# A change to a kernel

A Trainium2 kernel in raw Bass. Each change is traced through the code before it is run; then its result is given, and at the end why.

## The inputs

From the reference program:

~~~python
D_MODEL = 1024
BATCH = 1
SEQ = 256
DEPTH = 2
NORM_EPS = 1e-6
D_FF = 256 * ((8 * D_MODEL // 3 + 255) // 256)
CHUNK = 64
MIX_W = D_MODEL
M_DH = 64
M_W = MIX_W // 4
M_HEADS = M_W // M_DH
R_DH = 64
R_W = MIX_W // 4
R_HEADS = R_W // R_DH
ROPE_BASE = 10000.0
G_DH = 128
G_W = MIX_W - M_W - R_W
G_HEADS = G_W // G_DH
CONV_K = 4
IN_SIZES = (M_W, M_W, M_W, M_W, M_HEADS, M_HEADS,
            R_W, R_W, R_W, R_W,
            G_W, G_W, G_W, G_W, G_HEADS, G_HEADS)
IN_W = sum(IN_SIZES)
D_MIX = D_MODEL
GLA_HEADS = 4
GLA_WIDTH = D_MIX // 2
GLA_DV = GLA_WIDTH // GLA_HEADS
GLA_DK = GLA_DV // 2
GLA_GATE_RANK = 16
GLA_GATE_NORMALIZER = 16.0
SGU_WIDTH = D_MIX - GLA_WIDTH
SGU_GROUPS = 4
SGU_GROUP_DIM = SGU_WIDTH // SGU_GROUPS
SGU_WINDOW = 128
COL_Q = GLA_HEADS * GLA_DK
COL_K = GLA_HEADS * GLA_DK
COL_V = GLA_WIDTH
COL_R = GLA_WIDTH
COL_A = GLA_GATE_RANK
COL_SU = SGU_WIDTH
COL_SV = SGU_WIDTH
PEER_HEADS = 8
PEER_NKEYS = 128
PEER_TOPK = 16
PEER_DQ = 256
def setup_inputs(seed=0):
    out = dict(first_inputs(seed))
    for name, value in second_inputs(seed + 1).items():
        if name != "x":
            out[name + "_2"] = value
    return out
def setup_inputs(seed=0):
    import zlib
    import numpy as np
    out = dict(_drawn_inputs(seed))
    spreads = {}
    factors = {'m_i_bias': 64.0,
     'm_out_norm': 4.452,
     'r_out_norm': 4.469,
     'g_out_norm': 3.413,
     'ffn2_norm': 3.595,
     'b_gate_2': 4.482,
     'gla_norm_g_2': 7.229,
     'sgu_ln_g_2': 7.656,
     'sgu_ln_b_2': 18.335,
     'sgu_b_2': 17.37}
    for name, (base, spread) in spreads.items():
        noise = np.random.default_rng([zlib.crc32(name.encode()), seed]).standard_normal(out[name].shape)
        drawn = base * np.exp(spread * noise) if base else spread * noise
        out[name] = __import__('jax').numpy.asarray(drawn.astype(out[name].dtype))
    for name, factor in factors.items():
        out[name] = (out[name] * factor).astype(out[name].dtype)
    return out
~~~

## The kernel

This version passes the check below. Parts that the changes do not touch are left out, as marked.

~~~python
from contextlib import ExitStack
import numpy as np
import concourse.bass as bass
from concourse import mybir
F32 = mybir.dt.float32
U32 = mybir.dt.uint32
F32R = mybir.dt.float32r
F16 = mybir.dt.float16
ALU = mybir.AluOpType
ACT = mybir.ActivationFunctionType
AX_X = mybir.AxisListType.X
P = 128
D = 1024
T = 256
NB = T // P
DC = D // P
DEPTH = 2
D_FF = 2816
FT = D_FF // P
SBUF_BASE = 16512
RING = 3
SPLIT = 3
NKEYS = 128
TOPK = 16
PH = 8
HK = PH * TOPK
# ... lines 27 to 31 left out
UNITS_BODY = 12
U_FIRST = 92
POOL_LOWS = 18
EXP_AT = (19, 39, 76)
ZEROED = 16
# ... lines 37 to 43 stand in the diff
C_RET, C_COS, C_SIN, C_N1 = 0, 1024, 1088, 1152
P_FFN1, P_MIX, P_FFN2, P_Y, P_CONV = 0, 8, 16, 24, 32
# ... lines 46 to 50 left out
Q_TOK = Q_K1 + 256
Q_N = Q_TOK + 1
# ... lines 53 to 78 left out
    for part, stages in parts:
# ... lines 80 to 86 left out
def build_program(nc, x, stream, consts, consts1, levels, p1, p2, swt, wa, wgu, rows1, rows2, rows3, out):
    ctx = ExitStack()
    with ctx:
        def sem(name):
            return ctx.enter_context(nc.semaphore(name))
# ... lines 92 to 100 stand in the diff
        wsp = at("wsp", place, [P, SPLIT, 2, 1024], F32R)
        place += 4 * SPLIT * 2048
# ... lines 103 to 121 stand in the diff
        topi = at("topi", place + 1024, [P, 2 * PH, TOPK], U32)
        posi = at("posi", place + 3072, [P, PH, TOPK], U32)
# ... lines 124 to 127 left out
        pr2 = at("pr2", place, [P, DEPTH, Q_N])
        place += -(-4 * DEPTH * Q_N // 32) * 32
        st = at("st", place, [P, 32])
        moments = st[:, 24:28].rearrange("p (b s) -> p b s", b=NB)
        gmx = at("gmx", place + 128, [P, PH])
# ... lines 133 to 136 left out
        back = (back0, back1, back23[:, 0, :], back23[:, 1, :])
        assert SBUF_BASE + place + 1248 + 1024 <= nc.sbuf_usable_end and SBUF_BASE >= nc.sbuf_base
        W = [ctx.enter_context(nc.psum_tensor(f"work{i}", [P, 512], F32)) for i in range(4)]
        ACC = [ctx.enter_context(nc.psum_tensor(f"acc{i}", [P, 512], F32)) for i in range(4)]
        ident = cst[:, C_ID:C_ID + 128]
# ... lines 142 to 144 left out
        used = [0]
# ... lines 146 to 232 left out
        used[0] = mark
# ... lines 234 to 249 left out
        sq2 = area(512)
# ... lines 251 to 258 stand in the diff
        slot_loaded = [sem(f"slot_loaded{i}") for i in range(RING)]
        unit_done = sem("unit_done")
# ... lines 261 to 274 left out
        h_back = sem("h_back")
# ... lines 276 to 281 stand in the diff
        zeroed = sem("zeroed")
        scattered = sem("scattered")
        oh_equal = sem("oh_equal")
# ... lines 285 to 291 stand in the diff
        high_done = sem("high_done")
# ... lines 293 to 296 left out
        act_low = sem("act_low")
# ... lines 298 to 301 left out
        def ev(name):
            if name not in named:
                named[name] = sem(name)
            return named[name]
# ... lines 306 to 309 left out
        class Group:
            def __init__(self, part, name):
                self.k, self.j, self.u = BASE[part, name]
            def bank(self, q):
                return W[(self.k + q) % 4]
            def claim(self, pe, q, it=0):
                n = (self.k + q) // 4
                if n > 0:
                    pe.wait_ge(bank_free[(self.k + q) % 4], n + it)
            def ready(self, eng, q):
                eng.wait_ge(job_done, self.j + q + 1)
            def ready_unit(self, eng, i, it=0):
                eng.wait_ge(unit_done, self.u + i + 1 + it)
            def free(self, ins, q):
                ins.then_inc(bank_free[(self.k + q) % 4], 1)
            def freed(self, eng, q, it=0):
                eng.wait_ge(bank_free[(self.k + q) % 4], (self.k + q) // 4 + 1 + it)
            def unit(self, pe, i, it=0):
                n = self.u + i
                pe.wait_ge(low_done, n + 1 + it)
                return wsp[:, n % SPLIT, :, :]
        class Pairs(Group):
            def bank(self, c):
                return W[(self.k + c // 2) % 4][:, T * (c % 2):T * (c % 2) + T]
            def both(self, c):
                return W[(self.k + c // 2) % 4][:, :]
            def free(self, ins, c, n=1):
# ... lines 337 to 344 stand in the diff
            def __call__(self, ins):
# ... lines 346 to 348 left out
        class Splitter:
            def __init__(self, eng, high):
                self.eng, self.high, self.next = eng, high, 0
            def one(self, n, it=0, body=6):
                src, dst = ring[:, n % RING, :], wsp[:, n % SPLIT, :, :]
                if self.high:
                    self.eng.wait_ge(slot_loaded[n % RING], 16 * (n // RING + 1) + (16 * body // RING) * it)
                    if n >= SPLIT:
                        self.eng.wait_ge(unit_done, n - SPLIT + 1 + body * it)
                    self.eng.activation(dst[:, 0, :], src, ACT.Copy).then_inc(high_done, 1)
                else:
                    self.eng.wait_ge(high_done, n + 1 + body * it)
                    self.eng.tensor_tensor(dst[:, 1, :], src, dst[:, 0, :].bitcast(F32), ALU.subtract)\
                        .then_inc(low_done, 1)
            def upto(self, n):
                while self.next <= min(n, UNITS - 1):
                    self.one(self.next)
                    self.next += 1
# ... lines 367 to 381 left out
        def _(sp):
            sp.dma_start(h[:, 0, :], x[0:P, :]).then_inc(x_in[0], 16)
            sp.dma_start(h[:, 1, :], x[P:T, :]).then_inc(x_in[1], 16)
            sp.dma_start(cst[:, :], consts).then_inc(first_in, 16)
            sp.dma_start(pr1[:, :, :], p1.rearrange("l p n -> p l n")).then_inc(first_in, 16)
            for n in range(RING):
                sp.dma_start(ring[:, n, :], stream[n]).then_inc(slot_loaded[n], 16)
            def load(n, it=0, body=0):
                sp.wait_ge(low_done, n - RING + 1 + body * it)
                sp.dma_start(ring[:, n % RING, :], stream[bass.ds(it * body + n, 1)].rearrange("a p n -> p (a n)"))\
                  .then_inc(slot_loaded[n % RING], 16)
            def loads(a, b):
                rounds = (b - a) // RING
                if rounds > 1:
# ... lines 396 to 398 left out
                    a += RING * rounds
                for n in range(a, min(b, UNITS)):
# ... lines 401 to 415 stand in the diff
                U, U2, V = (Group(f"peer{l}", name) for name in ("U", "U2", "V"))
# ... lines 417 to 423 left out
                for q in range(full * UNITS_BODY, NKEYS - 2):
                    load(U.u + ahead + q)
                    if q < U_FIRST:
                        act_out(U, l, q, q)
# ... lines 428 to 434 stand in the diff
                for q in range(NKEYS - 2, NKEYS):
                    act_out(U2, l, q, q - U_FIRST)
                sp.wait_ge(unit_done, V.u)
                second_back(l, 2)
                second_back(l, 3)
# ... lines 440 to 446 stand in the diff
                with sp.Fori(0, full) as it:
                    for q in range(UNITS_BODY):
# ... lines 449 to 455 left out
            for b in range(NB):
                sp.wait_ge(ev("out_ready"), b + 1)
                sp.dma_start(out[P * b:P * b + P, :], h[:, b, :]).then_inc(stored, 16)
            sp.wait_ge(stored, 16 * NB)
        served = [0]
        def serve(pool, a, times=1):
            for _ in range(times):
                served[0] += 1
                pool.wait_ge(ev("square_ready"), served[0])
                pool.tensor_tensor(a, a, mhalf.broadcast_to(a.shape), ALU.pow).then_inc(ev("rsqrt_ready"), 1)
# ... lines 466 to 486 left out
        def _(pool):
            def load_rows(a, b):
                pool.dma_start(rows[:, 0:a.shape[0]], a.partition_broadcast(P)).then_inc(rows_in, 16)
                pool.dma_start(rows[:, 1024:1024 + b.shape[0]], b.partition_broadcast(P)).then_inc(rows_in, 16)
# ... lines 491 to 512 left out
            for l in range(DEPTH):
# ... lines 514 to 538 left out
                pool.dma_start(saved, h).then_inc(h_saved, 16)
                pool.wait_ge(h_saved, 16 * (l + 1))
                U = Group(f"peer{l}", "U")
                first = U.u + 3
                pool.wait_ge(low_done, first)
                with pool.Fori(0, POOL_LOWS // RING) as it:
                    for n in range(first, first + RING):
                        pool.wait_ge(high_done, n + 1 + RING * it)
# ... lines 547 to 553 stand in the diff
                        pool.wait_ge(scattered, ROUND * (PH * l + i))
                    for n in range(TOPK * i, TOPK * i + TOPK):
# ... lines 556 to 568 stand in the diff
        def _(pe):
            PARTS = ((0, 0), (0, 1), (1, 0))
            def busy_bank(G, q, n):
                G.claim(pe, q)
                for _ in range(n):
                    pe.matmul(G.bank(q)[:, :], lhsT=xsp[:, 0, 6, 0:128],
                              rhs=xcs[:, 4, :, :].rearrange("p s t -> p (s t)"), start=True, stop=True)
            def product_unit(G, i, out_, it=0, x=None):
                w = G.unit(pe, i, it)
                for c in range(DC):
                    if x is not None:
# ... lines 580 to 583 left out
                mm.then_inc(unit_done, 1)
            def wide_unit(G, i, out_, it=0, x=None):
# ... lines 586 to 593 left out
                mm.then_inc(unit_done, 1)
            def norm_xT(part, src, first, second, busy, between=None):
                G = Pairs(part, "xT")
                for q in range(4):
                    G.claim(pe, q)
                for _ in range(busy):
                    pe.matmul(G.both(6), lhsT=xsp[:, 0, 6, 0:128], rhs=xcs[:, 4, :, :].rearrange("p s t -> p (s t)"),
                              start=True, stop=True)
                for c in range(DC):
                    if c == 0:
                        pe.wait_ge(ev(first[0]), first[1])
                    elif c == DC // 2 and first[0] == "xs_ready":
                        pe.wait_ge(ev(first[0]), first[1] + 1)
                    pe.transpose(G.bank(c)[:, 0:128], src[:, 0, 128 * c:128 * c + 128], ident)
                if between is not None:
                    acc_claim(pe, between)
                    for _ in range(6):
                        pe.matmul(ACC[0][:, :], lhsT=xsp[:, 0, 6, 0:128],
                                  rhs=xcs[:, 4, :, :].rearrange("p s t -> p (s t)"), start=True, stop=True)
                for c in range(DC):
                    if c == 0:
                        pe.wait_ge(ev(second[0]), second[1])
                    elif c == DC // 2 and second[0] == "xs_ready":
# ... lines 617 to 632 left out
            def down_unit(G, i, act, first, last, it=0):
                w = G.unit(pe, i, it)
                for b in range(NB):
                    order = [(m, n) for n in range(2) for m in range(3)] if last else [(m, n) for m in range(3) for n in range(2)]
                    for m, n in order:
                        pa, pw = PARTS[m]
                        mm = pe.matmul(ACC[2 * b + n][:, :], lhsT=act[:, pa, 128 * b:128 * b + 128],
                                       rhs=w[:, pw, 512 * n:512 * n + 512],
                                       start=(first and m == 0), stop=(last and m == 2))
                        if last and m == 2 and n == 0:
                            mm.then_inc(ev("half_block"), 1)
                    if last and b == 0:
                        mm.then_inc(ev("first_block"), 1)
                mm.then_inc(unit_done, 1)
# ... lines 647 to 1087 left out
            def peer(part, l):
# ... lines 1089 to 1119 left out
                pe.wait_ge(ev("sel_ready"), 3 * (l + 1))
# ... lines 1121 to 1124 left out
                U2 = Group(part, "U2")
                for q in range(U_FIRST, NKEYS):
                    U2.claim(pe, q - U_FIRST)
                    product_unit(U2, q - U_FIRST, U2.bank(q - U_FIRST)[:, 0:T])
                    for g in range(groups_behind(q - 1), groups_behind(q)):
# ... lines 1130 to 1133 left out
                        slot = oh[:, g % OH_SLOTS]
# ... lines 1135 to 1138 left out
                        mm.then_inc(g_done, 1)
                G = Group(part, "V")
                pe.wait_ge(g_moved, GROUPS * (l + 1))
# ... lines 1142 to 1148 stand in the diff
                    for q in range(6):
# ... lines 1150 to 1155 stand in the diff
                mix1(f"mix1{l}", l)
                ffn(f"ffn2{l}", 3 * l + 3, (2 * l + 1) * FT)
# ... lines 1158 to 1161 left out
        def _(act):
            step = Chain(act, act_step)
            split = Splitter(act, True)
            def xsp_highs(part, name, gain, first=0, n=DC, dst=xsp):
                G = Group(part, name)
                for q in range(n):
                    c = first + q
                    G.ready(act, q)
                    act.activation(dst[:, 0, c, :], G.bank(q)[:, 0:T], ACT.Copy,
                                   scale=1.0 if gain is None else gain[:, c:c + 1]).then_inc(xsp_high, 1)
# ... lines 1172 to 1218 left out
                def gate(t, it=0):
                    G.freed(act, 2 * t, it)
                    if tiles + t >= 2:
                        act.wait_ge(prod_done, tiles + t - 1 + 2 * it)
                    act.activation(sil[:, t % 2, :], gsum[:, t % 2, :], ACT.Silu).then_inc(silu_done, 1)
# ... lines 1224 to 1481 left out
            def peer(part, l):
# ... lines 1483 to 1491 left out
                for q in range(4):
                    G.ready(act, q)
                    G.free(act.activation(sc1[:, 512 * q:512 * q + 512], G.bank(q)[:, :], ACT.Copy), q)
                G, U2 = Group(part, "U"), Group(part, "U2")
# ... lines 1496 to 1510 stand in the diff
                exponentials(0, selv[:, 0, 2, 0:HK // 2])
# ... lines 1512 to 1514 left out
                exponentials(2, selv[:, 1, 2, :])
                activate_all(EXP_AT[2], U_FIRST)
# ... lines 1517 to 1554 stand in the diff
            for l in range(DEPTH):
                ffn(f"ffn1{l}", l, P_FFN1, f"ffn2{l - 1}" if l else None, 2 * l * FT)
# ... lines 1557 to 1564 left out
        def _(dve):
            step = Chain(dve, dve_step)
            ts, tt, stt = dve.tensor_scalar, dve.tensor_tensor, dve.scalar_tensor_tensor
# ... lines 1568 to 1605 left out
            def rms(part, gain):
                rms_scale()
                for b in range(NB):
                    scaled()
                    for n in range(2):
                        s = slice(512 * n, 512 * n + 512)
                        ts(xs[:, b, s], h[:, b, s], st[:, 2 + b:3 + b], None, ALU.mult).then_inc(ev("xs_ready"), 1)
# ... lines 1613 to 1620 left out
                    dve.wait_ge(first_in, 32)
# ... lines 1622 to 1634 stand in the diff
                    hs = h[:, b, 512 * n:512 * n + 512]
# ... lines 1636 to 1643 left out
            def add_to_h(part, last, scale_acc, scale_h):
                add_block(0, last, scale_acc, scale_h)
                add_block(1, last, scale_acc, scale_h)
                h_added(dve, part)
            def ffn(part, l, gain, tiles):
# ... lines 1649 to 1665 left out
                def low(t, it=0):
                    dve.wait_ge(prod_done, tiles + t + 1 + 2 * it)
                    dve.wait_ge(act_high, tiles + t + 1 + 2 * it)
                    tt(hsp[:, t % 2, 1, :], prod[:, t % 2, :], hsp[:, t % 2, 0, :].bitcast(F32), ALU.subtract)\
                        .then_inc(act_low, 1)
# ... lines 1671 to 1686 left out
                gate_sum(FT - 1)
                split.upto(G.u + 3 * FT - 1)
# ... lines 1689 to 1695 stand in the diff
                    summed[0] += 1
                    dve.wait_ge(ev("head_sums"), summed[0])
                    ts(ss[:, b, :], ss[:, b, :], 1.0 / d, eps, ALU.mult, ALU.add).then_inc(ev("square_ready"), 1)
# ... lines 1699 to 1707 left out
            def mix1(part, l):
# ... lines 1709 to 1953 left out
                for b in range(NB):
                    summed[0] += 1
                    dve.wait_ge(ev("head_sums"), summed[0])
                    ts(ssq[:, b, :], ssq[:, b, :], 1.0 / 128, EPS1, ALU.mult, ALU.add).then_inc(ev("square_ready"), 1)
# ... lines 1958 to 1967 left out
                ins.then_inc(ev("y_ready"), 1)
# ... lines 1969 to 1975 stand in the diff
                for b in range(NB):
# ... lines 1977 to 1991 left out
                if part is None:
                    dve.memset(st[:, 31:32], 0.0).then_inc(side_free, 1)
# ... lines 1994 to 2018 left out
            def mix2(part, l):
# ... lines 2020 to 2108 left out
                dve.memset(st[:, 31:32], 0.0).then_inc(rows_free, 1)
# ... lines 2110 to 2125 left out
                dve.memset(st[:, 30:31], 0.0).then_inc(ev("y_ready"), 1)
# ... lines 2127 to 2133 stand in the diff
                step(dve.match_replace(tmp, vals[:, 0:8], src, LOWEST))
# ... lines 2135 to 2138 left out
            def peer(part, l):
                split.upto(Group(part, "tt").u + 1)
                x_lows(part, None)
                U = Group(part, "U")
# ... lines 2143 to 2183 left out
                def less_the_first(b, first, n):
                    g3 = by_head(b, first, n)
# ... lines 2186 to 2188 left out
                def gates_of(b, first, n):
                    exps[0] += 1
                    g3 = by_head(b, first, n)
# ... lines 2192 to 2199 stand in the diff
                    step(ts(spots[:, k], selv[:, 0, 0, k], 256.0, pr2[:, l, Q_TOK:Q_TOK + 1], ALU.mult, ALU.add))
# ... lines 2201 to 2212 left out
                dve.wait_ge(low_done, split.next)
# ... lines 2214 to 2219 left out
                dve.memset(st[:, 31:32], 0.0).then_inc(acc_free, 1)
# ... lines 2221 to 2251 left out
                for m in range(2):
# ... lines 2253 to 2258 stand in the diff
                S = Group(part, "selT")
# ... lines 2260 to 2267 left out
                def one_hot(g):
                    n = GROUPS * l + g
                    if g >= OH_SLOTS:
                        dve.wait_ge(g_done, n - OH_SLOTS + 1)
                    slot = oh[:, g % OH_SLOTS]
# ... lines 2273 to 2275 left out
                def gate_parts(g):
                    n = GROUPS * l + g
                    dve.wait_ge(oh_equal, n + 1)
                    slot = oh[:, g % OH_SLOTS]
# ... lines 2280 to 2289 left out
                U2 = Group(part, "U2")
# ... lines 2291 to 2302 stand in the diff
                gate(1)
# ... lines 2304 to 2307 left out
                for q in range(NKEYS - 4, NKEYS):
# ... lines 2309 to 2320 stand in the diff
                    low(j)
# ... lines 2322 to 2328 stand in the diff
            for l in range(DEPTH):
# ... lines 2330 to 2376 left out
    first = {n: u for n, (_, _, u) in BASE.items()}
    def put(part, name, a, i=0, step=1):
# ... lines 2379 to 2399 left out
        for name, at, n in (("ttk", 0, 4), ("ttv", 4, 4), ("ttq0", 8, 2), ("ttq1", 10, 2), ("ttm0", 12, 2), ("ttm1", 14, 2)):
# ... lines 2401 to 2404 left out
        for at, name in ((P_FFN1, "ffn1_norm"), (P_MIX, "mix_norm"), (P_FFN2, "ffn2_norm")):
# ... lines 2406 to 2411 left out
        gates = np.concatenate([s[4], s[5], s[14], s[15]], 1)
# ... lines 2413 to 2433 left out
    rows2 = np.stack([np.stack([v["ln_in_g_2"], v["ln_in_b_2"]])] +
                     [np.stack([v[f"ln{n}_g_2"][l], v[f"ln{n}_b_2"][l]]) for l in range(DEPTH) for n in (1, 2)])
# ... lines 2436 to 2452 left out
~~~

## The check

Each version is built for the chip and then run in the instruction-level simulator with its race detector on. The run must end, and the outputs must be finite and agree with the reference within bounds. A version can fail by a data race, a semaphore race, a deadlock, NaN or inf, wrong values, a read of memory that it has not written, or a refusal by the build. The simulator fills memory that was never written with NaN and refuses most reads of bytes that still belong to an earlier tile.

## Change 1, to the kernel above

~~~diff
--- before.py
+++ after.py
@@ -37,7 +37,20 @@
 RESTORE_AT = 40
 OH_SLOTS = 3
 GATE_SCALE = 2.0 ** 15
-GROUPS = P // 4
+FETCHED = 64
+TD = T - FETCHED
+KEPT = TD - P
+GROUPS = KEPT // 4
+HALF_K = TOPK // 2
+ROWS = PH * HALF_K
+SLOTS = 7
+ROUNDS = ROWS // SLOTS
+BY_POOL = (1, 3, 5)
+BATCH = 16
+BATCHES = ROWS // BATCH
+SEGMENTS = ((0, 2, 1), (2, 4, 2), (4, 6, 3), (6, 9, 4))
+ROW_AT = (1, 2, 4, 6, 7, 9, 11)
+USES = [len(range(s, ROWS, SLOTS)) for s in range(SLOTS)]
 ROUND = 16 * TOPK
 C_ID, C_TRI, C_ONE, C_IOTA = 0, 128, 256, 384
 C_N = C_IOTA + 128
@@ -92,9 +105,22 @@
         def at(name, place, shape, dt=F32):
             t = nc.alloc_sbuf_tensor_at(name, shape, dt, offset=SBUF_BASE + place)
             return t[tuple(slice(0, n) for n in shape)]
-        arena = at("arena", 0, [P, NKEYS * T])
+        arena = at("arena", 0, [P, NKEYS * TD])
         ysp = at("ysp", 0, [P, 2, 4, T], F32R)
         scratch = at("scratch", 0, [P, NKEYS * T])
+        place = 4 * NKEYS * TD
+        fetched = at("fetched", place, [P, SLOTS, D])
+        place += 4 * SLOTS * D
+        acts = at("acts", place, [P, 4, P])
+        place += 16 * P
+        gidx = at("gidx", place, [P, 2, HK], U32)
+        place += 8 * HK
+        fgate = at("fgate", place, [P, HK])
+        place += 4 * HK
+        coef = at("coef", place, [P, ROWS])
+        place += 4 * ROWS
+        assert place <= 4 * NKEYS * T
+        packed = fetched[:, 0, :]
         place = 4 * NKEYS * T
         ring = at("ring", place, [P, RING, 1024])
         place += 4 * RING * 1024
@@ -103,19 +129,22 @@
         xcs = at("xsp", place, [P, DC, 2, T], F32R)
         xsp = xcs.rearrange("p c s t -> p s c t")
         back23 = at("back23", place, [P, 2, T])
+        row_total = at("row_total", place + 2048, [P, D])
+        row_total2 = at("row_total2", place + 2048 + 4 * D, [P, D])
+        fold = at("fold", place + 2048 + 8 * D, [P, 192])
         place += 16384
         h = at("h", place, [P, NB, D])
         sc1 = at("scores", place, [P, 2048])
         rows = at("rows_sb", place + 8192, [P, 2048])
         oh = at("one_hots", place, [P, OH_SLOTS, 3, 2, NKEYS, 2], F16)
         selT = at("selT", place + 8192 + 4 * 1280, [P, 4, P], F16)
-        acts = at("acts", place + 8192 + 4 * 1536, [P, 4, P])
         hits = at("hits", place + 8192 + 4 * 768, [P, 2048], F16)
         topf2 = at("topf2", place + 8192 + 4 * 1792, [P, 2 * PH, TOPK, 2], F16)
         cst = at("cst", place + 16384, [P, C_N])
         iota2 = at("iota2", place + 16384 + 4 * C_TRI, [P, NKEYS, 2], F16)
         place += 16384 + 4 * C_N
         hsp = at("hsp", place, [P, 2, 2, T], F32R)
+        gsp = at("gsp", place, [P, 2, TD, 2], F32R)
         spots = at("spots", place + 2048, [P, HK], U32)
         back1 = at("back1", place + 4096, [P, T])
         topv = at("topv", place, [P, 2 * PH, TOPK])
@@ -251,8 +280,9 @@
         ssq2 = area(NB, 4)
         bst = area(NB, 6)
         bag = area(NB, 2)
+        assert used[0] <= NKEYS * TD
         qT = arena[:, 0:16 * T].rearrange("p (a t) -> p a t", a=16)
-        gates = arena[:, :].rearrange("p (j t) -> p j t", j=NKEYS)[:, :, P:T]
+        gates = arena[:, :].rearrange("p (j t) -> p j t", j=NKEYS)[:, :, P:TD]
         selv = rows[:, 0:3 * 2 * HK].rearrange("p (b s k) -> p b s k", b=NB, s=3)
         cand = rows[:, 768:1792].rearrange("p (h n) -> p h n", h=PH // 2)
         cand2 = rows[:, 1792:2048]
@@ -276,6 +306,7 @@
         saved = nc.dram_tensor("h_saved_dram", (P, NB, D), F32, kind="Internal").ap()
         second_dram = [nc.dram_tensor(f"second_dram{l}", (NKEYS * P * T, 1), F32, kind="Internal").ap() for l in range(DEPTH)]
         second_rows = [d.rearrange("(j p t) o -> j p (t o)", j=NKEYS, p=P) for d in second_dram]
+        value_rows = stream.rearrange("n p d -> (n p) d")
         row_dram = [nc.dram_tensor(f"row_dram{l}", (4, T), F32, kind="Internal").ap() for l in range(DEPTH)]
         rows_out = sem("rows_out")
         bm_in = sem("bm_in")
@@ -285,7 +316,15 @@
         oh_ready = sem("oh_ready")
         g_done = sem("g_done")
         g_moved = sem("g_moved")
-        acts_out = sem("acts_out")
+        rows_moved = sem("rows_moved")
+        gates_moved = sem("gates_moved")
+        row_in = [sem(f"row_in{i}") for i in range(SLOTS)]
+        elem_in = sem("elem_in")
+        totals_clear = sem("totals_clear")
+        row_scaled = sem("row_scaled")
+        used_dve = sem("used_dve")
+        used_pool = sem("used_pool")
+        packed_out = sem("packed_out")
         acts_slot = [sem(f"acts_slot{i}") for i in range(4)]
         back_in = [sem(f"back_in{i}") for i in range(4)]
         gated = sem("gated")
@@ -337,8 +376,11 @@
                 ins.then_inc(bank_free[(self.k + c // 2) % 4], n)
             def freed(self, eng, c):
                 eng.wait_ge(bank_free[(self.k + c // 2) % 4], (self.k + c // 2) // 4 + 1 + c % 2)
-        def spills(slot):
-            return len([j for j in range(U_FIRST, NKEYS) if j % 4 == slot])
+        SPILLS = NKEYS // 4
+        def by_dve(m):
+            return len([n for n in range(m) if n % SLOTS not in BY_POOL])
+        def by_pool(m):
+            return len([n for n in range(m) if n % SLOTS in BY_POOL])
         class Chain:
             def __init__(self, eng, semaphore):
                 self.eng, self.sem, self.n = eng, semaphore, 0
@@ -401,15 +443,12 @@
                     load(n)
             def act_out(U, l, j, q, it=0):
                 U.freed(sp, q, (UNITS_BODY // 4) * it)
-                if j < U_FIRST:
-                    sp.dma_start(second_rows[l][bass.ds(it * UNITS_BODY + j, 1)][:, :, P:T].rearrange("a p t -> p (a t)"),
-                                 arena[:, bass.ds(it * (UNITS_BODY * T) + j * T + P, P)]).then_inc(acts_out, 16)
-                else:
-                    sp.dma_start(second_rows[l][j][:, P:T], acts[:, j % 4, :]).then_inc(acts_slot[j % 4], 16)
+                sp.dma_start(second_rows[l][bass.ds(it * UNITS_BODY + j, 1)][:, :, P:T].rearrange("a p t -> p (a t)"),
+                             acts[:, j % 4, :]).then_inc(acts_slot[j % 4], 16)
             def second_back(l, j, it=0):
                 if j >= 4:
                     sp.wait_ge(gated, NKEYS * l + j - 3 + it * UNITS_BODY)
-                sp.dma_start(back[j % 4], second_rows[l][bass.ds(it * UNITS_BODY + j, 1)].rearrange("a p t -> p (a t)"))\
+                sp.dma_start(back[j % 4][:, 0:TD], second_rows[l][bass.ds(it * UNITS_BODY + j, 1)][:, :, 0:TD].rearrange("a p t -> p (a t)"))\
                   .then_inc(back_in[j % 4], 16)
             at_unit = RING
             for l in range(DEPTH):
@@ -428,7 +467,8 @@
                     else:
                         act_out(U2, l, q, q - U_FIRST)
                     if q == NKEYS - 6:
-                        sp.wait_ge(acts_out, 16 * U_FIRST * (l + 1))
+                        for s in range(4):
+                            sp.wait_ge(acts_slot[s], 16 * (SPILLS * l + 1))
                         sp.wait_ge(scattered, ROUND * PH * (l + 1))
                         second_back(l, 0)
                         second_back(l, 1)
@@ -440,7 +480,7 @@
                 load(U.u + ahead + NKEYS - 2)
                 load(U.u + ahead + NKEYS - 1)
                 for s in range(4):
-                    sp.wait_ge(acts_slot[s], 16 * (l + 1) * spills(s))
+                    sp.wait_ge(acts_slot[s], 16 * SPILLS * (l + 1))
                 for j in range(4, 7):
                     second_back(l, j)
                 full = (NKEYS - 7) // UNITS_BODY
@@ -547,7 +587,33 @@
                         dst = wsp[:, n % SPLIT, :, :]
                         pool.tensor_tensor(dst[:, 1, :], ring[:, n % RING, :], dst[:, 0, :].bitcast(F32), ALU.subtract)                            .then_inc(low_done, 1)
                 pool.wait_ge(zeroed, 16 * ZEROED * (l + 1))
+                def low_halves(a):
+                    return a.rearrange("p (h k) -> p h k", h=PH)[:, :, 0:HALF_K]
+                def high_halves(a):
+                    return a.rearrange("p (h k) -> p h k", h=PH)[:, :, HALF_K:TOPK]
+                def place_of(m):
+                    return TOPK * (m // HALF_K) + m % HALF_K
+                def fetch(m):
+                    r, k = m % SLOTS, place_of(m)
+                    if m >= SLOTS:
+                        if r in BY_POOL:
+                            pool.wait_ge(used_pool, by_pool(ROWS) * l + by_pool(m - SLOTS + 1))
+                        else:
+                            pool.wait_ge(used_dve, by_dve(ROWS) * l + by_dve(m - SLOTS + 1))
+                    pool.indirect_dma_start(out=fetched[:, r, :], out_offset=None, in_=value_rows,
+                                            in_offset=bass.IndirectOffsetOnAxis(gidx[:, 0, k:k + 1], 0))\
+                        .then_inc(row_in[r], 16)
+                def fetch_act(m):
+                    k = place_of(m)
+                    pool.indirect_dma_start(out=coef[:, m:m + 1], out_offset=None, in_=second_dram[l],
+                                            in_offset=bass.IndirectOffsetOnAxis(gidx[:, 1, k:k + 1], 0))\
+                        .then_inc(elem_in, 16)
                 for i in range(PH):
+                    if i == PH - 1:
+                        pool.wait_ge(ev("sel_ready"), 3 * (l + 1))
+                        for w in range(2):
+                            pool.dma_start(low_halves(gidx[0:64, w, :]), high_halves(gidx[64:P, w, :])).then_inc(rows_moved, 16)
+                        pool.dma_start(low_halves(fgate[0:64, :]), high_halves(fgate[64:P, :])).then_inc(gates_moved, 16)
                     if i % (PH // 2) == 0:
                         pool.wait_ge(ev("sel_ready"), 3 * l + i // (PH // 2) + 1)
                     if PH * l + i:
@@ -556,13 +622,41 @@
                         pool.indirect_dma_start(out=second_dram[l], in_=selv[:, 0, 2, n:n + 1], in_offset=None,
                                                 out_offset=bass.IndirectOffsetOnAxis(spots[:, n:n + 1], 0),
                                                 compute_op=ALU.add).then_inc(scattered, 16)
-                pool.wait_ge(scattered, ROUND * PH * (l + 1))
-                pool.wait_ge(g_done, GROUPS * (l + 1))
-                pool.wait_ge(gated, NKEYS * l + RESTORE_AT)
-                pool.dma_start(h, saved).then_inc(h_back, 16)
+                pool.wait_ge(rows_moved, 32 * (l + 1))
+                for m in range(SLOTS):
+                    fetch(m)
+                pool.wait_ge(unit_done, Group(f"peer{l}", "V").u)
+                pool.memset(row_total, 0.0)
+                pool.memset(row_total2, 0.0).then_inc(totals_clear, 1)
                 for s in range(4):
-                    pool.wait_ge(acts_slot[s], 16 * (l + 1) * spills(s))
-                load_rows(rows2[2 * l + 2, 0], rows2[2 * l + 2, 1])
+                    pool.wait_ge(acts_slot[s], 16 * SPILLS * (l + 1))
+                for m in range(BATCH):
+                    fetch_act(m)
+                more = BATCH
+                for t in range(ROUNDS):
+                    for r in range(SLOTS):
+                        m = SLOTS * t + r
+                        if r in BY_POOL:
+                            n = by_pool(ROWS) * l + by_pool(m)
+                            pool.wait_ge(row_scaled, n + 1)
+                            pool.wait_ge(totals_clear, l + 1)
+                            if n:
+                                pool.wait_ge(used_pool, n)
+                            pool.tensor_tensor(row_total2, row_total2, fetched[:, r, :], ALU.add).then_inc(used_pool, 1)
+                        if m + SLOTS < ROWS:
+                            fetch(m + SLOTS)
+                        while more < min(ROWS, BATCH + (4 * m + 6) // 3):
+                            fetch_act(more)
+                            more += 1
+                    if t == 3:
+                        pool.wait_ge(scattered, ROUND * PH * (l + 1))
+                        pool.wait_ge(g_done, GROUPS * (l + 1))
+                        pool.wait_ge(gated, NKEYS * l + RESTORE_AT)
+                        pool.dma_start(h, saved).then_inc(h_back, 16)
+                        load_rows(rows2[2 * l + 2, 0], rows2[2 * l + 2, 1])
+                pool.wait_ge(used_dve, by_dve(ROWS) * (l + 1))
+                pool.wait_ge(used_pool, by_pool(ROWS) * (l + 1))
+                pool.tensor_tensor(row_total, row_total, row_total2, ALU.add).then_inc(ev("rows_added"), 1)
                 serve(pool, moments[:, 0, 1:2])
                 serve(pool, moments[:, 1, 1:2])
         @block.tensor
@@ -1142,7 +1236,23 @@
                 def value_unit(i, first, last, it=None):
                     n = 0 if it is None else it
                     pe.wait_ge(act_low, n * 6 + (TILES + NKEYS * l + i + 1))
-                    down_unit(G, i, hsp[:, i % 2, :, :], first, last, 6 * n)
+                    w = G.unit(pe, i, 6 * n)
+                    both = gsp[:, i % 2, :, :].rearrange("p t s -> p (t s)")
+                    act = gsp[:, i % 2, :, :]
+                    for m in range(2):
+                        for n in range(2):
+                            mm = pe.matmul(ACC[2 + n][:, :], lhsT=both[:, 2 * P:2 * TD], rhs=w[:, m, 512 * n:512 * n + 512],
+                                           start=(first and m == 0), stop=(last and m == 1))
+                    if last:
+                        mm.then_inc(ev("packed_done"), 1)
+                    order = [(m, n) for n in range(2) for m in range(3)] if last else [(m, n) for m in range(3) for n in range(2)]
+                    for m, n in order:
+                        pa, pw = PARTS[m]
+                        mm = pe.matmul(ACC[n][:, :], lhsT=act[:, 0:P, pa], rhs=w[:, pw, 512 * n:512 * n + 512],
+                                       start=(first and m == 0), stop=(last and m == 2))
+                        if last and m == 2 and n == 0:
+                            mm.then_inc(ev("half_block"), 1)
+                    mm.then_inc(unit_done, 1)
                 value_unit(0, True, False)
                 value_unit(1, False, False)
                 with pe.Fori(0, 20) as it:
@@ -1150,6 +1260,13 @@
                         value_unit(2 + q, False, False, it)
                 for q in range(122, 128):
                     value_unit(q, False, q == 127)
+                pe.wait_ge(ev("rows_added"), l + 1)
+                for n in range(2):
+                    pe.wait_ge(packed_out, 2 * l + n + 1)
+                    c = slice(512 * n, 512 * n + 512)
+                    pe.matmul(ACC[2 + n][:, :], lhsT=fold[:, 64:192], rhs=row_total[:, c], start=True, stop=False)
+                    mm = pe.matmul(ACC[2 + n][:, :], lhsT=fold[:, 0:P], rhs=packed[:, c], start=False, stop=True)
+                    mm.then_inc(ev("first_block" if n else "half_block"), 1)
             pe.wait_ge(first_in, 32)
             for l in range(DEPTH):
                 ffn(f"ffn1{l}", 3 * l + 1, 2 * l * FT)
@@ -1496,15 +1613,21 @@
                 def activate(q, it=0):
                     split.one(G.u + q + 3, it, UNITS_BODY)
                     G.ready_unit(act, q, it * UNITS_BODY)
-                    G.free(act.activation(arena[:, bass.ds(it * (UNITS_BODY * T) + q * T, T)], G.bank(q)[:, 0:T], ACT.Gelu), q)
+                    if q >= 4:
+                        act.wait_ge(acts_slot[q % 4], 16 * (SPILLS * l + q // 4) + (4 * UNITS_BODY) * it)
+                    act.activation(arena[:, bass.ds(it * (UNITS_BODY * TD) + q * TD, P)], G.bank(q)[:, 0:P], ACT.Gelu)
+                    G.free(act.activation(acts[:, q % 4, :], G.bank(q)[:, P:T], ACT.Gelu), q)
                 def exponentials(n, g):
                     act.wait_ge(ev("smx_ready"), 3 * l + n + 1)
                     act.activation(g, g, ACT.Exp).then_inc(ev("smx_exp"), 1)
                 def activate_all(first, last):
                     rounds = (last - first) // UNITS_BODY
-                    with act.Fori(0, rounds) as it:
-                        for q in range(first, first + UNITS_BODY):
-                            activate(q, it)
+                    if rounds > 1:
+                        with act.Fori(0, rounds) as it:
+                            for q in range(first, first + UNITS_BODY):
+                                activate(q, it)
+                    else:
+                        rounds = 0
                     for q in range(first + rounds * UNITS_BODY, last):
                         activate(q)
                 activate_all(0, EXP_AT[0])
@@ -1517,38 +1640,53 @@
                 split.next = G.u + U_FIRST + 3
                 V = Group(part, "V")
                 def stage(j, it=0):
-                    act.wait_ge(gated, it * 6 + (NKEYS * l + j + 1))
+                    act.wait_ge(gated, it * 12 + (NKEYS * l + j + 1))
                     if j >= 2:
-                        V.ready_unit(act, j - 2, it * 6)
-                    act.activation(hsp[:, j % 2, 0, :], arena[:, bass.ds(it * (6 * T) + j * T, T)], ACT.Copy)\
+                        V.ready_unit(act, j - 2, it * 12)
+                    act.activation(gsp[:, j % 2, :, 0], arena[:, bass.ds(it * (12 * TD) + j * TD, TD)], ACT.Copy)\
                        .then_inc(act_high, 1)
+                def scale_row(m, it=0):
+                    r = m % SLOTS
+                    act.wait_ge(row_in[r], 16 * (USES[r] * l + m // SLOTS + 1) + 16 * it)
+                    act.activation(fetched[:, r, :], fetched[:, r, :], ACT.Copy, scale=coef[:, bass.ds(it * SLOTS + m, 1)])\
+                       .then_inc(row_scaled, 1)
                 for q in range(U_FIRST, NKEYS):
                     i = q - U_FIRST
                     split.upto(G.u + q + 3)
                     U2.ready_unit(act, i)
-                    if i >= 4:
-                        act.wait_ge(acts_slot[q % 4], 16 * (spills(q % 4) * l + i // 4))
-                    act.activation(arena[:, q * T:q * T + P], U2.bank(i)[:, 0:P], ACT.Gelu)
+                    act.wait_ge(acts_slot[q % 4], 16 * (SPILLS * l + q // 4))
+                    act.activation(arena[:, q * TD:q * TD + P], U2.bank(i)[:, 0:P], ACT.Gelu)
                     U2.free(act.activation(acts[:, q % 4, :], U2.bank(i)[:, P:T], ACT.Gelu), i)
                     if q == NKEYS - 2:
                         stage(0)
                     for g in range(groups_behind(q - 1), groups_behind(q)):
-                        if g == 0:
-                            act.wait_ge(acts_out, 16 * U_FIRST * (l + 1))
                         act.wait_ge(g_done, GROUPS * l + g + 1)
                         act.activation(gates[:, :, 4 * g:4 * g + 4],
                                        ACC[g % 4][:, :].rearrange("p (t j) -> p j t", t=4), ACT.Copy,
                                        scale=1.0 / GATE_SCALE).then_inc(g_moved, 1)
                 stage(1)
                 G = V
-                with act.Fori(0, 20) as it:
-                    for j in range(2, 8):
-                        stage(j, it)
-                        split.one(G.u + j + 1, it)
+                split.next = G.u + 3
+                for j in range(2, 14):
+                    stage(j)
+                    split.upto(G.u + j + 1)
+                for first, last, batches in SEGMENTS:
+                    act.wait_ge(ev("coef_ready"), BATCHES * l + batches)
+                    with act.Fori(0, last - first) as it:
+                        for j in range(12):
+                            k = 14 + 12 * first + j
+                            stage(k, it)
+                            split.one(G.u + k + 1, it, 12)
+                            if j in ROW_AT and ROW_AT.index(j) in BY_POOL:
+                                scale_row(SLOTS * first + ROW_AT.index(j), it)
                 split.next = G.u + 123
                 for j in range(122, 128):
                     stage(j)
                     split.upto(G.u + j + 1)
+                act.wait_ge(ev("packed_done"), l + 1)
+                act.wait_ge(used_dve, by_dve(ROWS) * (l + 1))
+                for n in range(2):
+                    act.activation(packed[:, 512 * n:512 * n + 512], ACC[2 + n][:, :], ACT.Copy).then_inc(packed_out, 1)
                 split.upto(G.u + 129)
                 ln_squares()
             yg = pr2[:, :, Q_GAIN:Q_GAIN + 8]
@@ -1622,13 +1760,13 @@
                 x_lows(part, gain)
             blocks = [0]
             def add_block(b, last, scale_acc, scale_h, sums=False):
-                G, i = last
+                G, i, folded = last
                 if b == 0:
                     blocks[0] += 1
                 for n in range(2):
                     if n == 0:
                         dve.wait_ge(ev("half_block"), NB * (blocks[0] - 1) + b + 1)
-                    elif b == 0:
+                    elif (b == 0) != folded:
                         dve.wait_ge(ev("first_block"), blocks[0])
                     else:
                         G.ready_unit(dve, i)
@@ -1689,7 +1827,7 @@
                 up(FT - 1)
                 low(FT - 1)
                 split.upto(G.u + 3 * FT)
-                add_to_h(part, (G, 3 * FT - 1), 0.5, 1.0)
+                add_to_h(part, (G, 3 * FT - 1, False), 0.5, 1.0)
             summed = [0]
             def head_norms(G, q, d, eps, dst, gate, buf, ss):
                 for b in range(NB):
@@ -1969,7 +2107,7 @@
                 split.upto(Group(part, "wout0").u + 4)
                 xsp_lows(part, "yT1", pr1[:, l, P_Y:P_Y + 8], 4, 4)
                 split.upto(Group(part, "wout1").u + 4)
-                add_to_h(part, (Group(part, "wout1"), 3), 1.0, 1.0)
+                add_to_h(part, (Group(part, "wout1"), 3, False), 1.0, 1.0)
             normed = [0]
             def layer_norm(n, part=None, last=None):
                 normed[0] += 1
@@ -2127,7 +2265,7 @@
                 split.upto(K.u + 21)
                 xsp_lows(part, "yT1", yg[:, l, :], 4, 4)
                 split.upto(Group(part, "wout").u + DC)
-                layer_norm(3 * l + 2, part, (Group(part, "wout"), DC - 1))
+                layer_norm(3 * l + 2, part, (Group(part, "wout"), DC - 1, False))
             def top16(vals, idx, src, tmp, between=None):
                 step(dve.max(vals[:, 0:8], src))
                 step(dve.max_index(idx[:, 0:8], vals[:, 0:8], src))
@@ -2192,8 +2330,35 @@
                     dve.wait_ge(ev("smx_exp"), exps[0])
                     step(dve.tensor_reduce(gmx[:, 0:n], g3, AX_X, ALU.add))
                     step(dve.reciprocal(gmx[:, 0:n], gmx[:, 0:n]))
-                    tt(g3, g3, gmx[:, 0:n].unsqueeze(2).broadcast_to([P, n, TOPK]), ALU.mult)\
-                        .then_inc(ev("sel_ready"), 1)
+                    by = gmx[:, 0:n].unsqueeze(2).broadcast_to([P, n, TOPK])
+                    if b:
+                        step(tt(fgate.rearrange("p (h k) -> p h k", h=n), g3, by, ALU.mult))
+                    tt(g3, g3, by, ALU.mult).then_inc(ev("sel_ready"), 1)
+                def rows_of():
+                    e = cand2[:, 0:HK]
+                    step(stt(e, selv[:, 1, 1, :], 128.0, selv[:, 1, 0, :], ALU.mult, ALU.add))
+                    step(ts(gidx[:, 0, :], e, float(P * Group(part, "V").u), None, ALU.add))
+                    step(ts(e, e, 0.5, 256.0, ALU.add, ALU.mult))
+                    step(ts(gidx[:, 1, :], e, pr2[:, l, Q_TOK:Q_TOK + 1], None, ALU.add))
+                def coefficients(b):
+                    m = slice(BATCH * b, BATCH * (b + 1))
+                    if b == 0:
+                        dve.wait_ge(gates_moved, 16 * (l + 1))
+                    dve.wait_ge(elem_in, 16 * (ROWS * l + BATCH * (b + 1)))
+                    c = coef[:, m].rearrange("p (h k) -> p h k", k=HALF_K)
+                    heads = BATCH // HALF_K
+                    g = fgate.rearrange("p (h k) -> p h k", k=TOPK)[:, heads * b:heads * (b + 1), 0:HALF_K]
+                    step(tt(c, c, g, ALU.mult))
+                    dve.memset(st[:, 31:32], 0.0).then_inc(ev("coef_ready"), 1)
+                def add_row(m, it=0):
+                    r = m % SLOTS
+                    n = by_dve(ROWS) * l + by_dve(m)
+                    per_round = SLOTS - len(BY_POOL)
+                    dve.wait_ge(row_in[r], 16 * (USES[r] * l + m // SLOTS + 1) + 16 * it)
+                    if n:
+                        dve.wait_ge(used_dve, n + per_round * it)
+                    stt(row_total, fetched[:, r, :], coef[:, bass.ds(it * SLOTS + m, 1)], row_total, ALU.mult, ALU.add)\
+                        .then_inc(used_dve, 1)
                 def spots_of(first, n):
                     k = slice(TOPK * first, TOPK * (first + n))
                     step(stt(selv[:, 0, 0, k], selv[:, 0, 1, k], 128.0, selv[:, 0, 0, k], ALU.mult, ALU.add))
@@ -2253,6 +2418,7 @@
                     low_next()
                     look_up(1, 0, PH, m, low_next)
                 less_the_first(1, 0, PH)
+                rows_of()
                 low_next(3)
                 gates_of(1, 0, PH)
                 split.upto(U.u + U_FIRST + 1)
@@ -2291,12 +2457,12 @@
                 V = Group(part, "V")
                 def gate(j, it=0):
                     dve.wait_ge(back_in[j % 4], 16 * (NKEYS // 4) * l + 16 * (j // 4 + 1) + 48 * it)
-                    a = arena[:, bass.ds(it * (12 * T) + j * T, T)]
-                    tt(a, a, back[j % 4], ALU.mult).then_inc(gated, 1)
+                    a = arena[:, bass.ds(it * (12 * TD) + j * TD, TD)]
+                    tt(a, a, back[j % 4][:, 0:TD], ALU.mult).then_inc(gated, 1)
                 def low(j, it=0):
                     dve.wait_ge(act_high, it * 12 + (TILES + NKEYS * l + j + 1))
-                    tt(hsp[:, j % 2, 1, :], arena[:, bass.ds(it * (12 * T) + j * T, T)],
-                       hsp[:, j % 2, 0, :].bitcast(F32), ALU.subtract).then_inc(act_low, 1)
+                    tt(gsp[:, j % 2, :, 1], arena[:, bass.ds(it * (12 * TD) + j * TD, TD)],
+                       gsp[:, j % 2, :, 0].bitcast(F32), ALU.subtract).then_inc(act_low, 1)
                 dve.wait_ge(g_moved, GROUPS * (l + 1))
                 gate(0)
                 split.upto(V.u - 1)
@@ -2309,12 +2475,28 @@
                     U2.freed(dve, q - U_FIRST)
                 split.upto(V.u + 2)
                 gate(2)
-                with dve.Fori(0, 10) as it:
-                    for j in range(2, 14):
-                        gate(j + 1, it)
-                        low(j, it)
-                        split.one(V.u + j + 1, it, 12)
+                for j in range(2, 14):
+                    gate(j + 1)
+                    low(j)
+                    split.upto(V.u + j + 1)
+                    if j == 4:
+                        step(dve.memset(fold, 0.0))
+                        turns = ident.rearrange("p (t s) -> p t s", s=2)
+                        step(tt(fold[:, 0:64], turns[:, :, 0], turns[:, :, 1], ALU.add))
+                        step(tt(fold[:, 128:192], ident[:, 0:64], ident[:, 64:128], ALU.add))
+                dve.wait_ge(totals_clear, l + 1)
+                for first, last, batches in SEGMENTS:
+                    coefficients(batches - 1)
+                    with dve.Fori(0, last - first) as it:
+                        for j in range(12):
+                            k = 14 + 12 * first + j
+                            gate(k + 1, it)
+                            low(k, it)
+                            split.one(V.u + k + 1, it, 12)
+                            if j in ROW_AT and ROW_AT.index(j) not in BY_POOL:
+                                add_row(SLOTS * first + ROW_AT.index(j), it)
                 split.next = V.u + 123
+                add_row(ROWS - 1)
                 for j in range(122, 128):
                     if j + 1 < NKEYS:
                         gate(j + 1)
@@ -2322,7 +2504,7 @@
                     split.upto(V.u + j + 1)
                 dve.wait_ge(h_back, 16 * (l + 1))
                 dve.memset(st[:, 31:32], 0.0).then_inc(side_free, 1)
-                layer_norm(3 * l + 3, part, (V, NKEYS - 1))
+                layer_norm(3 * l + 3, part, (V, NKEYS - 1, True))
             yg = pr2[:, :, Q_GAIN:Q_GAIN + 8]
             for b in range(NB):
                 dve.wait_ge(x_in[b], 16)
~~~

### Trace

1. Hunks in order.
   - Constants: TD=192, KEPT=64, GROUPS=16, ROWS=64, SLOTS=7, BATCH=16, SEGMENTS.
   - SBUF: arena shrinks; fetched, acts, gidx, fgate and coef fill its tail; row_total, row_total2 and fold alias xsp; gsp aliases hsp.
   - New semaphores row_in[7], elem_in, used_dve, used_pool, row_scaled, packed_out and others; acts_out is removed.
   - SP: every activation row goes through acts, and second_back reads 0:TD.
   - Pool: index moves, row fetches, element fetches, its share of the additions.
   - PE: packed value matmuls in ACC[2], ACC[3], then fold matmuls.
   - ACT: activate, stage, scale_row, packed copies.
   - DVE: add_block order, rows_of, coefficients, add_row, segments.

2. Space. The arena ends at 4·128·192 = 98304. Adding 28672 + 2048 + 1024 + 512 + 256 gives 130816, below 131072. In xsp, 2048 + 4096 + 4096 + 768 = 11008, below 16384. gsp takes 3072 bytes, inside hsp's 4096. Its slot 1 (1536..3071) covers spots at 2048..2559. stage(1) waits for `gated` of row 1, which needs second_back(1), and SP issues that after `scattered` is complete. The overlap is ordered.

3. Can acts be overwritten before it is stored? activate(q) waits for `16 * (SPILLS * l + q // 4) + (4 * UNITS_BODY) * it`. For q=4 that is 16, the store of row 0. The loop from 39 adds 48 per trip, and twelve rows give each slot three stores, 48. At q=127 it asks for 16·31. Each store of a slot is issued after the preceding one was awaited, so these values are exact. SP at q=122 asks 16·(32l+1) per slot, which proves rows 0..3 are in DRAM. The later wait of 16·32(l+1) covers rows 4 to 127.

4. Are the gates in arena overwritten? Gelu now writes only P columns per row, and gates occupy P:TD, so the removed acts_out wait has nothing left to guard there. second_back brings activations for tokens 128..191 and DVE multiplies them by those gates. The product is right.

5. Indices. e = second·128 + first. Value rows are 128·V.u + e, matching `"n p d -> (n p) d"`. Elements are (e+0.5)·256 + token = 256e + 128 + token, matching `(j p t)`. The largest is about 4.2 million, below 2^24, so the Vector engine's fp32 arithmetic keeps them exact. Partitions 64..127 keep k=0..7, and partitions 0..63 receive k=8..15 of the same tokens. place_of(63) = 16·7+7 = 119, inside 128. gidx is written under step before sel_ready reaches 3(l+1), and fetch waits for rows_moved 32(l+1).

6. Row slots. fetch(7) waits for used_dve of one, row 0 consumed; fetch(8) waits for used_pool of one, row 1 consumed. Each slot has its own row_in, and these waits for the slot's previous row leave only one of its fetches outstanding. Row 63 uses slot 0 and is consumed by add_row(ROWS-1). ACT overwrites packed, the same slot, only after all used_dve increments. Both accumulators wait for their own previous addition, and totals_clear precedes the first one.

7. Packed product. both[:, 256:384] is 64 tokens times two parts, 128 columns. The two weight halves sum into ACC[2+n]. fold adds adjacent pairs for outputs 0..63, and fold[:,64:192] adds partitions p and p+64 into outputs 64..127. PE waits for packed_out before restarting each bank. With folded True, b=0 n=1 waits for unit V's last increment and b=1 n=1 waits for first_block, which matches PE's order.

8. Does elem_in identify its DMAs? All 64 element fetches use `.then_inc(elem_in, 16)`. coefficients(b) waits for `16 * (ROWS * l + BATCH * (b + 1))`. For b=0, l=0 it is 256. Fetches 0..15 go first. The next element fetch follows fetch(7), which waits for used_dve of one, and add_row(0) comes after coefficients(0). The first wait is exact.

9. For b=1 the value is 512, and DVE reaches that wait after segment 0..1, once it has issued the addition of row 13. Pool's loop is `while more < min(ROWS, BATCH + (4 * m + 6) // 3)`. At m=11 the bound is 16 + 50//3 = 32, so fetches through 31 are out. At m=12 it is 16 + 54//3 = 34, so fetches 32 and 33 are issued.

10. What must precede m=12's fetches? r=5 belongs to Pool: it waits for row_scaled of row 12, adds it, then fetch(19) waits for used_pool 6, its own sixth increment. ACT scales row 12 at j=9 of the second trip; DVE adds row 13 at j=11 and only then waits for 512. Nothing on Pool waits for coefficients(1) or for element DMAs 16..31 to finish. Fetch 32 can therefore be in flight with fetch 31 before the wait passes.

11. Could queue order repair this? The Trainium skill's page on DMA says completion increments of two DMAs in flight sharing a semaphore can fill one another's count, and that DMAs on one queue are not ordered by completion. Fetch 32's increments can meet the threshold while part of coef column 31 is missing. The wait is not tied to one set of increments.

12. Does it repeat? For b=2 the threshold is 768. At m=23 the bound is 16 + 98//3 = 48; at m=24 it is 16 + 102//3 = 50. Row 24 is Pool's too, and DVE's wait comes after row 27, so fetches 48 and 49 overlap that wait. For b=3 no further element fetch exists in the layer, so 1024 is exact.

13. Deadlock check. Pool's h restore after t=3 needs `gated` 40, while rows through 27 are consumed around value row 61. ACT's coef_ready wait depends on DVE, whose first fourteen value rows need no later ACT stage. rows_added needs all 64 rows, which do not depend on the final PE matmuls. No cycle appears.

14. Weighing: arithmetic, space and slot reuse close. The remaining defect is elem_in at 512 and 768, where later element fetches can contribute to a wait intended for earlier ones. The possible early read of coef is its consequence, and the semaphore ambiguity would be met first. The forecast is a semaphore race; the uncertainty is whether the checker treats same-queue increments as ordered.

Verdict before the run: it fails with a semaphore race (chance of passing: 36 in 100).

### Result

The version failed with a semaphore race.

~~~text
SemaphoreRace: DVE (I-22991) waits for semaphore $140 elem_in >= 512, which can be met by Pool (I-2227) (incremented it to 400), Pool (I-2230) (incremented it to 416), Pool (I-2237) (incremented it to 432), Pool (I-2248) (incremented it to 448), Pool (I-2255) (incremented it to 464), Pool (I-2258) (incremented it to 480), Pool (I-2269) (incremented it to 496), Pool (I-2276) (incremented it to 512) and also by Pool (I-2237) (incremented it to 432), Pool (I-2248) (incremented it to 448), Pool (I-2255) (incremented it to 464), Pool (I-2258) (incremented it to 480), Pool (I-2269) (incremented it to 496), Pool (I-2276) (incremented it to 512), Pool (I-2287) (incremented it to 528), Pool (I-2290) (incremented it to 544): on hardware the wait may pass after either.
~~~

## Trying a fix

Steps 9 to 12 found this fault: `elem_in >= 512` is 384 plus fetches 24..31; increments to 528 and 544 are fetches 32 and 33, which can replace 24 and 25. Alternating batches between two semaphores also mends 768, without delaying Pool.

~~~diff
--- before.py
+++ after.py
@@ -320,5 +320,5 @@
         gates_moved = sem("gates_moved")
         row_in = [sem(f"row_in{i}") for i in range(SLOTS)]
-        elem_in = sem("elem_in")
+        elem_in = [sem(f"elem_in{i}") for i in range(2)]
         totals_clear = sem("totals_clear")
         row_scaled = sem("row_scaled")
@@ -608,5 +608,5 @@
                     pool.indirect_dma_start(out=coef[:, m:m + 1], out_offset=None, in_=second_dram[l],
                                             in_offset=bass.IndirectOffsetOnAxis(gidx[:, 1, k:k + 1], 0))\
-                        .then_inc(elem_in, 16)
+                        .then_inc(elem_in[m // BATCH % 2], 16)
                 for i in range(PH):
                     if i == PH - 1:
@@ -2345,5 +2345,5 @@
                     if b == 0:
                         dve.wait_ge(gates_moved, 16 * (l + 1))
-                    dve.wait_ge(elem_in, 16 * (ROWS * l + BATCH * (b + 1)))
+                    dve.wait_ge(elem_in[b % 2], 16 * BATCH * (BATCHES // 2 * l + b // 2 + 1))
                     c = coef[:, m].rearrange("p (h k) -> p h k", k=HALF_K)
                     heads = BATCH // HALF_K
~~~

Each semaphore receives 256 per batch, two batches per layer. Fetch 32 follows fetch(7), hence coefficients(0); fetch 48 follows fetch(21), whose used_dve wait includes row 14, after coefficients(1). Layer 1 begins its element fetches after layer 0's waits. Every wait therefore counts one fixed set. One more semaphore is needed; the larger risk is a later race or wrong value hidden by this early stop. Chance of passing: 77 in 100.

The patched version read memory that it had not written, or went out of bounds.

~~~text
RuntimeError: Attempt to read data for sbuf tensor xsp_59 (id: 16) accessed memory that's potentially conflicting with
  - row_total2_62 (line 106, 
~~~

### A second try, on top of the first

The first try's cause is not contradicted: elem_in is no longer reported and a fault that it hid shows. The cut message names a refused read of xsp with row_total2 on its bytes. Each xcs slice holds 2·256·4 = 2048 bytes, so slice 4 is 8192..10239 from the base; row_total2 is 6144..10239. norm_xT reads `xcs[:, 4, :, :]` as filler, likely at the next part's start before xsp is rewritten. Step 2 checked only the total. The printed filler reads slices 4 and 6. Clear of them and back23, 2048..8191 holds row_total plus 2048 bytes; no second 4096-byte run remains. Halves of row_total2 fit in slices 3 and 7; row_total and fold already avoid the filler. Moving the totals avoids changing filler that omitted lines may repeat.

~~~diff
--- before.py
+++ after.py
@@ -131,5 +131,5 @@
         back23 = at("back23", place, [P, 2, T])
         row_total = at("row_total", place + 2048, [P, D])
-        row_total2 = at("row_total2", place + 2048 + 4 * D, [P, D])
+        row_total2 = [at(f"row_total2{i}", place + 6144 + 8192 * i, [P, 512]) for i in range(2)]
         fold = at("fold", place + 2048 + 8 * D, [P, 192])
         place += 16384
@@ -628,5 +628,6 @@
                 pool.wait_ge(unit_done, Group(f"peer{l}", "V").u)
                 pool.memset(row_total, 0.0)
-                pool.memset(row_total2, 0.0).then_inc(totals_clear, 1)
+                pool.memset(row_total2[0], 0.0)
+                pool.memset(row_total2[1], 0.0).then_inc(totals_clear, 1)
                 for s in range(4):
                     pool.wait_ge(acts_slot[s], 16 * SPILLS * (l + 1))
@@ -643,5 +644,6 @@
                             if n:
                                 pool.wait_ge(used_pool, n)
-                            pool.tensor_tensor(row_total2, row_total2, fetched[:, r, :], ALU.add).then_inc(used_pool, 1)
+                            pool.tensor_tensor(row_total2[0], row_total2[0], fetched[:, r, 0:512], ALU.add)
+                            pool.tensor_tensor(row_total2[1], row_total2[1], fetched[:, r, 512:1024], ALU.add).then_inc(used_pool, 1)
                         if m + SLOTS < ROWS:
                             fetch(m + SLOTS)
@@ -657,5 +659,6 @@
                 pool.wait_ge(used_dve, by_dve(ROWS) * (l + 1))
                 pool.wait_ge(used_pool, by_pool(ROWS) * (l + 1))
-                pool.tensor_tensor(row_total, row_total, row_total2, ALU.add).then_inc(ev("rows_added"), 1)
+                pool.tensor_tensor(row_total[:, 0:512], row_total[:, 0:512], row_total2[0], ALU.add)
+                pool.tensor_tensor(row_total[:, 512:1024], row_total[:, 512:1024], row_total2[1], ALU.add).then_inc(ev("rows_added"), 1)
                 serve(pool, moments[:, 0, 1:2])
                 serve(pool, moments[:, 1, 1:2])
~~~

The halves occupy 6144..8191 and 14336..16383, inside xsp's 16384 bytes and away from slices 4 and 6, row_total, fold and back23. Semaphore counts stay unchanged: the second instruction of each pair signals, and the halves cover the same partitions. The risks are an omitted filler reading another slice, a detector that wants a signal from the first half, or a further fault behind the refused read. Chance of passing: 72 in 100.

The patched version passed the check.

The pass, not run on a chip, confirms both edits together; no run tested the row_total2 split alone. The alternating semaphores cure the ambiguity, including at the 768 threshold, without an added wait. Moving the halves removes the printed overlap. Together the edits cost one more semaphore and a second Pool instruction for the clearing of `row_total2` and for each addition with it; the row sums stay. That the refused read came at the next part's start was a guess at left-out lines. The cut message does not name the reader either: that it was a filler matmul is inferred from the printed reads of slice 4. If so, its product is discarded, and the second edit meets the simulator's rule and mends no wrong value.

## Why change 1 failed

The deciding rule is that, among DMAs in flight that share a semaphore, an increment a wait does not count is safe only if ordered after the wait or after the increments that it counts. The Trainium skill's DMA page gives the danger: DMAs in flight that share a semaphore can fill each other's count. Before the change there were no element fetches and no elem_in.

A chip could be harmed: the same page reports stale data on trn2, and here `coefficients(1)` could multiply a `coef` column before its element lands, after which the late write would leave it ungated. Not run on a chip.

The second fault has another rule: the simulator refuses most reads through one tensor of bytes that another tensor placed over it now owns. A discarded product is no exception, so filler matmuls count as readers. Before the change the printed alias at xsp's base was back23, in slice 0, clear of the printed filler's slices 4 and 6.

The trace in hindsight. The forecast was right. Steps 9 to 11 decided it: the bounds 32 at m=11 and 34 at m=12 recount correctly. The result settles the closing doubt of step 14: the checker does not let the shared queue order these increments. Step 12's second ambiguous wait recounts correctly but is not named by the first message; the patched version removes it by alternating two semaphores.

Step 14 called elem_in the remaining defect and counted space as closed. The second run showed otherwise: step 2's sum for xsp is right, but a region that fits can still cover bytes that another instruction reads. Step 13's claim that no cycle appears was not tested to the end by the failing run; the patched version ran to its end. Step 4's account of the gates and step 5's token column lean partly on lines left out.

To carry over. When a change adds a stream of DMAs on one semaphore with waits at intermediate counts, compute how far the issuer can run past each threshold before the waiting engine gets there. A later DMA of that semaphore whose increments are ordered neither after the wait nor after the increments that it counts makes the count ambiguous, even on one queue. When it also places new tensors over an old one, list every reader of the old bytes, filler matmuls included; a size that fits is not enough.
